# Macaron transformer block: two gated feed-forward layers around normalized-QK attention

A Trainium2 kernel in Tile, and a series of changes to it. Each change is traced through the code, then its result is given.

The kernel runs a gated feed-forward layer, an attention mixer and a second gated feed-forward layer on 1024 tokens of width 1024, held as eight token tiles. Each operand is split into a high and a low part, and in the feed-forward layers and the projections `PASSES` multiplies three of the four pairs on the tensor engine, summing in PSUM. The SBUF tile `actT` carries the transposed activations of all eight token tiles: `to_actT` fills it for both feed-forward layers and for the QKV projection, and `finish` fills it with attention output for the output projection. The feed-forward products combine quadrants of `actT` with signed sums of quadrants (T1 to T4) that `combos` and `turn_combo` build. Tile derives the ordering of engines and DMAs from the bytes that each instruction reads and writes.

## The inputs

The reference program's inputs, by name, type and shape:

~~~text
x: float32 [1, 1024, 1024]
ffn1_pre_g: float32 [1, 1024]
ffn1_post_g: float32 [1, 1024]
ffn1_w_gate: float32 [1, 1024, 2816]
ffn1_w_up: float32 [1, 1024, 2816]
ffn1_w_down: float32 [1, 2816, 1024]
mix_pre_g: float32 [1, 1024]
mix_post_g: float32 [1, 1024]
w_qkv: float32 [1, 1024, 2304]
q_norm_g: float32 [1, 64]
k_norm_g: float32 [1, 64]
w_out: float32 [1, 1024, 1024]
ffn2_pre_g: float32 [1, 1024]
ffn2_post_g: float32 [1, 1024]
ffn2_w_gate: float32 [1, 1024, 2816]
ffn2_w_up: float32 [1, 1024, 2816]
ffn2_w_down: float32 [1, 2816, 1024]
~~~

## The kernel

This version passes the check below. Parts that the changes do not touch are left out, as marked.

~~~python
from contextlib import ExitStack
import numpy as np
import concourse.bass as bass
import concourse.tile as tile
from concourse import mybir
from concourse.masks import make_identity
from concourse._compat import with_exitstack
F32 = mybir.dt.float32
FR = mybir.dt.float32r
I32 = mybir.dt.int32
AF = mybir.ActivationFunctionType
OP = mybir.AluOpType
AX = mybir.AxisListType
PSUM = bass.MemoryType.PSUM
DRAM = bass.MemoryType.DRAM
S = 1024
D = 1024
DFF = 2816
NF = DFF // 128
HD = 64
NT = S // 128
LAG = 1
L1 = 6
L0 = 5
LB = 1
TS = (4, 5, 6, 7, 0, 1, 2, 3)
EPS = 1e-6
HI, LO = 0, 1
PASSES = ((HI, HI), (HI, LO), (LO, HI))
@with_exitstack
def tile_macaron_block(ctx, tc, x, f1_pre, f1_post, f1_g, f1_u, f1_d, mix_pre, mix_post, w_qkv,
                       qg, kg, w_out, f2_pre, f2_post, f2_g, f2_u, f2_d, rope_a, rope_b, mask, out):
    nc = tc.nc
    PE, ACT, DVE, POOL, SP = nc.tensor, nc.scalar, nc.vector, nc.gpsimd, nc.sync
    xv = x[0].rearrange("(h u c) d -> c h u d", h=2, c=4)
    ov = out[0].rearrange("(h u c) d -> c h u d", h=2, c=4)
    def xrow(v, T):
        return v[T // 2, T % 2]
    def f32(ap):
        return ap.bitcast(F32)
    def open_pool(name, **kw):
        kw.setdefault("bufs", 1)
        return tc.alloc_tile_pool(name=name, reuse_waits="tile", **kw)
    const = ctx.enter_context(tc.tile_pool(name="const", bufs=1))
    stat = ctx.enter_context(tc.tile_pool(name="stat", bufs=4))
    dram = ctx.enter_context(tc.tile_pool(name="scratch", bufs=1, space=DRAM))
    x1d = dram.tile([NT, 128, D], F32, name="x1d")
    x2d = dram.tile([NT, 128, D], F32, name="x2d")
    qkd = [dram.tile([8, 128, 8 + 2 * n, 128], F32, name=("qd", "kd")[n]) for n in range(2)]
    vd = dram.tile([8, 128, 10, 128], F32, name="vd")
    eps = const.tile([128, 1], F32, name="eps")
    POOL.memset(eps, EPS)
    ACT.activation(stat.tile([128, 1], F32, name="ss"), eps, AF.Sqrt)
    identr = const.tile([128, 128], FR, name="identr")
    actT = const.tile([128, 2, 8, NT, 128], FR, name="actT")
    ident = f32(identr)
    def load_bcast(t, g, scale=None):
        SP.dma_start(t, bass.AP(tensor=g.tensor, offset=g.offset, ap=[[0, 128], [1, g.shape[-1]]]))
        if scale is not None:
            POOL.tensor_scalar(t, t, scale, 1.0, op0=OP.mult, op1=OP.mult)
        return t
    MARK = {}
    def rstd(ss, n, inv, pool=None):
        b, y, t = [(pool or stat).tile([128, n], F32, name="rs_" + c, **({"bufs": 2} if pool else {})) for c in "byt"]
        ACT.activation(t, ss, AF.Sqrt, scale=inv, bias=eps)
        DVE.tensor_scalar(b, ss, -0.5 * inv, -0.5 * EPS, op0=OP.mult, op1=OP.add)
        DVE.reciprocal(y, t)
        if n == 1:
            DVE.scalar_tensor_tensor(t, y, b, y, op0=OP.mult, op1=OP.mult)
        else:
            DVE.tensor_tensor(t, y, y, op=OP.mult)
            DVE.tensor_tensor(t, t, b, op=OP.mult)
        DVE.scalar_tensor_tensor(y, t, 1.5, y, op0=OP.add, op1=OP.mult)
        return y
    def rms_scale(src, junk):
        ss = stat.tile([128, 1], F32, name="ss")
        ACT.activation(junk, src, AF.Square, accum_out=ss)
        return rstd(ss, 1, 1.0 / D)
    def rms_pair(srcs, junks):
        ss = stat.tile([128, 2], F32, name="ss2")
        for n in range(2):
            src = srcs[n] if len(junks[n].shape) == 2 else srcs[n].rearrange("p (k f) -> p k f", k=8)
            MARK["act"] = ACT.activation(junks[n], src, AF.Square, accum_out=ss[:, n:n + 1]).ins
        r = rstd(ss, 2, 1.0 / D)
        return [r[:, n:n + 1] for n in range(2)]
    def turn(src, hv, lv, ps):
        p = ps.tile([128, 4, 128], F32, name="pd")
        for j in range(4):
            PE.transpose(out=p[:, j, :], in_=src[:, 128 * j:128 * j + 128], identity=ident)
        ACT.activation(hv, p, AF.Copy)
        return DVE.tensor_tensor(lv, p, f32(hv), op=OP.subtract)
    def to_actT(T, xn, ps):
        for h in range(2):
            last = turn(xn[:, 512 * h:512 * h + 512], actT[:, HI, 4 * h:4 * h + 4, T, :],
                        actT[:, LO, 4 * h:4 * h + 4, T, :], ps)
        return last
    def split(hi, lo, raw, eng=POOL):
        ACT.activation(hi, raw, AF.Copy)
        return eng.tensor_tensor(lo, raw, f32(hi), op=OP.subtract).ins
    class Ffn:
        ORDER = ("P1", "P6", "P2", "P7", "P5", "P4", "P3")
        LAST = ("P1", "P6", "P7", "P2", "P4", "P5", "P3")
        BANK = {"P1": "a", "P2": "a", "P6": "b", "P7": "c", "P4": "c", "P5": "d", "P3": "d"}
        PAIRS = (NF - 2) // 2
        GROUPS = (tuple(range(PAIRS // 2)), tuple(range(PAIRS // 2, PAIRS)))
        BLOCKS = ("b11", "b12", "b21", "b22")
        WBUFS = 5
        HBUFS = 10
        AHEAD = 4
        def __init__(self, wg, wu, wd, tag, far):
# ... lines 111 to 123 left out
            for key in self.wanted:
                self.hd[key] = dram.tile([128, 512], F32, name=f"hd{tag}" + "_".join(str(z) for z in key))
            self.made = self.used = self.done = 0
            self.late = []
        def open_raw(self):
            self.raw = open_pool("raw" + self.tag, bufs=3, side=self.far)
        def open_w(self):
            self.w = open_pool("w" + self.tag, bufs=self.WBUFS, side=self.near)
        def open_dn(self):
            self.dn = open_pool("dn" + self.tag, bufs=self.HBUFS, side=self.near)
        def open_u(self):
            self.u = open_pool("u" + self.tag, side=self.near)
        def open_tx(self):
            self.tx = [open_pool(f"tx{n}{self.tag}", side=self.near) for n in range(3)]
            self.T = [p.tile([128, 2, 4, 4, 128], FR, name="tx") for p in self.tx]
        def close_tx(self, n):
            for _ in range(n):
                self.tx.pop().release()
        def load_gu(self, i, d):
            r = self.raw.tile([128, 2, 4, 128], F32, name="rawgu")
            for s, w in ((0, self.wg), (1, self.wu)):
                SP.dma_start(r[:, s], w[512 * d:512 * d + 512, 128 * i:128 * i + 128].rearrange("(k p) f -> p k f", p=128))
            self.RAW[i, d] = r
        def split_w(self, key, src, eng=POOL):
            w = self.w.tile([128, 2, 4, 128], FR, name="wgu")
            hi, lo = w[:, HI], w[:, LO]
            if len(src.shape) == 4:
                hi, lo = [z.rearrange("p k (s f) -> p s k f", s=2) for z in (hi, lo)]
            elif len(src.shape) == 2:
                hi, lo = [z.rearrange("p k f -> p (k f)") for z in (hi, lo)]
            self.W[key] = w
            return split(hi, lo, src, eng)
        def split_plain(self):
            for s in range(2):
                for d in range(2):
                    self.split_w((0, 2 * s + d), self.RAW[0, d][:, s])
            self.load_gu(1, 1)
        def feed(self):
            while self.made < len(self.tiles) and self.made - self.used < self.WBUFS:
                it = self.tiles[self.made]
                self.made += 1
                {"G": self.prepare, "D": self.prepare_down, "N": self.prepare_last}[it[0]](*it[1:])
        def prepare(self, i, prod):
# ... lines 167 to 174 left out
            if prod == "P7" and i == NF - 1:
                self.S["x"] = self.raw.tile([128, 2, 4, 128], F32, name="rawgu")[:, :, :, 0:64]
                tt(self.S["x"], b2, a1, op=sub)
            src = {"P1": a1, "P6": a1, "P7": self.S.get("x", a1), "P5": b1, "P2": a2, "P4": b2, "P3": a2}[prod]
            ins = self.split_w((i, prod), src, DVE if (i, prod) == (1, "P6") or prod in ("P5", "P3") else POOL)
            if prod == "P1":
                self.order = ins
            if prod == "P2":
                tt(a2, a2, a1, op=sub)
                if i < NF - 1:
                    tt(a1, b2, a1, op=sub)
        def open_down(self):
            self.dw = open_pool("dw" + self.tag, bufs=len(self.GROUPS[0]), side=self.far)
            for j in self.GROUPS[0]:
                self.load_block(j, "b11")
        def load_block(self, j, name):
            c, b = divmod(self.BLOCKS.index(name), 2)
            r = self.B[j, name] = self.dw.tile([128, 512], F32, name=name)
            SP.dma_start(r, self.wd[128 * (2 * j + c):128 * (2 * j + c) + 128, 512 * b:512 * b + 512])
        def load_left(self, n):
            for _ in range(n):
                if self.wanted:
                    key = self.wanted.pop(0)
                    self.A[key] = self.dn.tile([128, 512], F32, name="h")
                    SP.dma_start(self.A[key], self.hd[key])
        def prepare_down(self, k, j, part):
# ... lines 201 to 217 left out
            if k > 2:
                after = j + len(self.GROUPS[0])
                if after <= self.PAIRS:
                    self.load_block(after, {3: "b12", 4: "b21", 5: "b11", 6: "b22"}[k])
        def prepare_last(self, c, d):
            self.split_w(("N", c, d), self.B[self.PAIRS, self.BLOCKS[2 * c + d]], (DVE, POOL)[c])
        def rhs(self, name, hl, k):
            if name == "B11":
                return actT[:, hl, k, 0:4, :]
            if name == "B21":
                return actT[:, hl, 4 + k, 0:4, :]
            if name == "B22":
                return actT[:, hl, 4 + k, 4:8, :]
            if name in ("B12", "T4"):
                return actT[:, hl, k, 4:8, :]
            return self.T[int(name[1]) - 1][:, hl, :, k, :]
        def product(self, p, w, name, first, c0=0, c1=4):
            n = 0
            for k in range(4):
                for a, b in PASSES:
                    PE.matmul(p[:, c0:c1, :], w[:, a, k, :], self.rhs(name, b, k)[:, c0:c1, :],
                              start=(first and n == 0), stop=(n == 11), skip_group_check=True)
                    n += 1
        def bank(self, i, ps, b):
            if (i, b) not in self.P:
                self.P[i, b] = ps["ab".find(b) < 0].tile([128, 4, 128], F32, name="p" + b)
            return self.P[i, b]
        def plain(self, ps, half, parts=((0, 4),)):
            names = (("B11", "B21"), ("B12", "B22"))[half]
            for c0, c1 in parts:
                for s in range(2):
                    p = self.bank(0, ps, "abcd"[2 * half + s])
                    for d in range(2):
                        self.product(p, self.W[0, 2 * s + d], names[d], d == 0, c0, c1)
        def new_h(self, i, half):
            h = self.dn.tile([128, 512], F32, name="h")
            self.H.setdefault(i, {})[half] = h
            return h.rearrange("p (t f) -> p t f", t=4)
        def plain_end(self, half):
            h = self.new_h(0, half)
            ACT.activation(h, self.P[0, "ac"[half]], AF.Silu)
            DVE.tensor_tensor(h, h, self.P[0, "bd"[half]], op=OP.mult)
        def combos(self, y):
            for i in range(4):
                a0, a1, b0, b1 = [y[:, T, 512 * d:512 * d + 512] for T in (i, i + 4) for d in range(2)]
                for o, p, q in ((a0, b0, a0), (b0, b1, b0), (b1, b1, a0), (a1, a1, b1)):
                    DVE.tensor_tensor(o, p, q, op=OP.subtract)
        def turn_combo(self, name, y, ps):
            n = int(name[1])
            for i in range(4):
                T, d = {1: (i, 0), 2: (i + 4, 1), 3: (i + 4, 0), 4: (i, 1)}[n]
                hv, lv = [actT[:, z, 0:4, 4 + i, :] if n == 4 else self.T[n - 1][:, z, i] for z in (HI, LO)]
                turn(y[:, T, 512 * d:512 * d + 512], hv, lv, ps)
        def keep(self, j):
            a11, a21, a12, a22 = [self.H[2 * j + c][b] for c in range(2) for b in range(2)]
            s2, s3, s4 = [self.dn.tile([128, 512], F32, name="h") for _ in range(3)]
            for k, t in ((0, a11), (1, a12), (4, a22)):
                SP.dma_start(self.hd[k, j], t)
            for k, o, p, q, op in ((5, a21, a21, a22, OP.add), (2, s2, a21, a11, OP.subtract),
                                   (3, s3, a22, s2, OP.subtract), (6, s4, a12, s2, OP.subtract)):
                def made(k=k, o=o, p=p, q=q, op=op):
                    DVE.tensor_tensor(o, p, q, op=op)
                    SP.dma_start(self.hd[k, j], o)
                self.late.append(made)
        def down(self, k, j, y, ps, psd):
            A, B = [self.W[j, k, z].rearrange("p a k f -> p a (k f)") for z in range(2)]
# ... lines 284 to 287 left out
            for i in range(4):
                if first and start:
                    if k in (0, 3):
                        self.Q[i] = psd.tile([128, 512], F32, name="pd")
                    else:
                        b = "abcd"[i]
                        self.Q[i] = ps[i // 2].tile([128, 4, 128], F32, name="p" + b).rearrange("p t f -> p (t f)")
                p = self.Q[i]
                for n, (a, b) in enumerate(PASSES):
                    PE.matmul(p, A[:, a, 128 * i:128 * i + 128], B[:, b, :],
                              start=(first and start and n == 0), stop=(end and n == 2), skip_group_check=True)
                if not end:
                    continue
                def yv(T, d):
                    return y[:, T, 512 * d:512 * d + 512]
# ... lines 303 to 317 left out
        def split_h(self):
            for i in (NF - 2, NF - 1):
                for half in range(2):
                    src = self.A.pop(("h", i, half))
                    hv, lv = [self.dn.tile([128, 512], FR, name="h") for _ in range(2)]
                    ACT.activation(hv, src, AF.Copy)
                    DVE.tensor_tensor(lv, src, f32(hv), op=OP.subtract)
                    self.Hs[i, half] = (hv, lv)
        def add_late(self, n):
            for add in self.late[:n]:
                add()
            del self.late[:n]
        def gate_up(self, i, prod, ps, y, psd):
            def U(name):
                return self.u.tile([128, 4, 128], F32, name=name)
            tt, add, s = DVE.tensor_tensor, OP.add, self.S
            n = (self.ORDER if i < NF - 1 else self.LAST).index(prod)
            if i == 1 and 0 < n < 5:
                self.turn_combo(("T2", "T3", "T1", "T4")[n - 1], y, psd)
            p = self.bank(i, ps, self.BANK[prod])
            first = prod in ("P1", "P6", "P7", "P5")
            name = {"P1": "B11", "P6": "T2", "P7": "T3", "P5": "T1", "P2": "B21", "P4": "T4", "P3": "B22"}[prod]
# ... lines 340 to 371 left out
            if n == 6 and i == NF - 1:
# ... lines 373 to 375 left out
                self.U = self.us.tile([128, 4, 512], F32, name="U")
        def glu(self, dst, c, s):
            ACT.activation(s[64:128], c[0:64], AF.Silu)
            DVE.tensor_tensor(dst, s[64:128], c[64:128], op=OP.mult)
        def run(self, ps, y, psd):
            for it in self.items:
                self.feed()
                self.add_late(1)
                if it[0] == "G":
                    self.gate_up(*it[1:], ps, y, psd)
                    self.used += 1
                else:
                    self.down(*it[1:], y, ps, psd)
                    self.used += 2
            self.feed()
            self.split_h()
            self.dw.release()
            self.us.release()
        def tail(self, T, y, ps):
            for d in range(2):
                p = ps.tile([128, 512], F32, name="pd")
                n = 0
                for c in range(2):
                    B = self.W["N", c, d].rearrange("p a k f -> p a (k f)")
                    for a, b in PASSES:
                        PE.matmul(p, self.Hs[NF - 2 + c, T // 4][a][:, 128 * (T % 4):128 * (T % 4) + 128], B[:, b, :],
                                  start=(n == 0), stop=(n == 5))
                        n += 1
                yv = y[:, T, 512 * d:512 * d + 512]
                DVE.tensor_tensor(yv, yv, p, op=OP.add)
    def pre_norm(xn, r, g, how):
        if how == "D":
            DVE.scalar_tensor_tensor(xn, xn, r, g, op0=OP.mult, op1=OP.mult)
        else:
            POOL.tensor_tensor(xn, xn, g, op=OP.mult)
            ACT.activation(xn, xn, AF.Copy, scale=r)
    f1 = Ffn(f1_g, f1_u, f1_d, "1", "right")
    ypool = open_pool("y1", side="right")
    y = ypool.tile([128, NT, D], F32, name="y")
# ... lines 415 to 418 left out
    with tc.tile_pool(name="id0", bufs=1) as idp:
        id0 = idp.tile([128, 128], F32, name="id0")
# ... lines 421 to 423 left out
    for T in range(NT):
        SP.dma_start(y[:, T, :], xrow(xv, T))
        if T == 0:
            g_pre = load_bcast(f1.w.tile([128, D], F32, name="wgu"), f1_pre)
# ... lines 428 to 434 left out
    for T in range(NT):
        if T == 2:
            f1.split_plain()
        xn = y[:, T, :]
        if T < 2:
            rr = {T: rms_scale(xn, psj.tile([128, 1024], F32, name="junk"))}
        elif T % 2 == 0:
            rr = dict(zip((T, T + 1), rms_pair([y[:, T + n, :] for n in range(2)],
                                               [psj.tile([128, 1024], F32, name="junk") for _ in range(2)])))
        pre_norm(xn, rr[T], g_pre, "DDADADAD"[T])
        last = to_actT(T, xn, psd)
        if T == 3:
            f1.plain((psg0, None), 0, ((0, 2), (2, 4)))
            f1.plain_end(0)
    with tc.issue_after(last.ins):
        f1.combos(y)
    psj.release()
    psg1 = open_pool("psg11", space=PSUM)
    f1.plain((psg0, psg1), 1)
    f1.plain_end(1)
    f1.run((psg0, psg1), y, psd)
    def spare(n):
        return actT[:, n % 2, :, n // 2]
    def post_norm(Ts, g, res, dst, junk, xr):
        yt = [y[:, T, :] for T in Ts]
        r = rms_pair(yt, junk)
        for n, T in enumerate(Ts):
            SP.dma_start(xr[n], res(T))
            MARK["pool"] = POOL.tensor_tensor(yt[n], yt[n], g, op=OP.mult).ins
            DVE.scalar_tensor_tensor(yt[n], yt[n], r[n], xr[n], op0=OP.mult, op1=OP.add)
            SP.dma_start(dst(T), yt[n])
    COLS = [1792, 2048, 512, 0, 256, 768, 1024, 1280, 1536]
    WQ = {}
    def load_q_raw(j, pool, name="rawq"):
        raw = pool.tile([128, 8, 256], F32, name=name)
        c = COLS[j]
        for kk in range(2):
            SP.dma_start(raw[:, 4 * kk:4 * kk + 4, :],
                         w_qkv[0][512 * kk:512 * kk + 512, c:c + 256].rearrange("(k p) f -> p k f", p=128))
        return raw
    def split_q(j, pool, raw, name="wq"):
        w = pool.tile([128, 2, 8, 256], FR, name=name)
        WQ[j] = w
        for kk in range(2):
            split(w[:, HI, 4 * kk:4 * kk + 4, :], w[:, LO, 4 * kk:4 * kk + 4, :], raw[:, 4 * kk:4 * kk + 4, :])
    def qkv_mm(j, T, ps, bufs=3):
        p = ps.tile([128, 256], F32, name="pq", bufs=bufs)
        n = 0
        for k in range(8):
            for a, b in PASSES:
                PE.matmul(p, actT[:, a, k, T, :], WQ[j][:, b, k, :], start=(n == 0), stop=(n == 23))
                n += 1
        return p
    def edge(T):
        return T // 2, T % 2, 96 * (1 - T % 2)
    def store_v(half, T, p, pool):
        st = pool.tile([128, 4, 128], FR, name="vst", bufs=2)
        p4 = p.rearrange("p (h f) -> p h f", h=4)
        ACT.activation(st[:, :, 0:64], p4, AF.Copy)
        DVE.tensor_tensor(st[:, :, 64:128], p4, f32(st[:, :, 0:64]), op=OP.subtract)
        c, h, u0 = edge(T)
        hs = slice(4 * half, 4 * half + 4)
        SP.dma_start(vd[hs, :, 4 * h + c, :].rearrange("h p f -> p h f"), f32(st))
        SP.dma_start(vd[hs, 32 * c:32 * c + 32, 9 - h, :].rearrange("h p f -> p h f"), f32(st[u0:u0 + 32]))
    pre = open_pool("pre", side="right")
    g_mix = load_bcast(pre.tile([128, D], F32, name="gmix"), mix_pre)
    raws = [load_q_raw(j, pre, f"rawq{j}") for j in range(2)]
    g_post = load_bcast(f1.w.tile([128, D], F32, name="wgu"), f1_post, 0.5)
# ... lines 503 to 506 left out
    def post_first(Ts):
        for T in Ts:
            f1.tail(T, y, psd)
        junk = [spare(6), spare(7)] if Ts[0] == TS[0] else [psq.tile([128, D], F32, name="junk") for _ in Ts]
        xr = [pre.tile([128, D], F32, name="xr", bufs=2) for _ in Ts]
        post_norm(Ts, g_post, lambda T: xrow(xv, T), lambda T: x1d[T], junk, xr)
    def mix_norm(T):
        yt = [y[:, T + n, :] for n in range(2)]
        r = rms_pair(yt, [psq.tile([128, D], F32, name="junk") for _ in range(2)] if T != TS[0]
                     else [spare(6), spare(7)])
        for n in range(2):
            pre_norm(yt[n], r[n], g_mix, "D")
    post_first(TS[0:2])
    for t in range(2, NT + L1):
# ... lines 521 to 526 left out
        if t in (2, 4):
            j = t // 2 - 1
            with tc.issue_after(MARK["act"]), tc.issue_after(MARK["pool"]):
                split_q(j, wq1, raws[j], f"wq{j}")
        if t == NT:
            raw2 = [f1.dn.tile([128, 2, 256], F32, name="h") for _ in range(4)]
# ... lines 533 to 535 left out
        if 0 <= t - L0 < NT:
            T = TS[t - L0]
            to_actT(T, y[:, T, :], psd)
        if 0 <= t - L1 < NT:
            T = TS[t - L1]
# ... lines 541 to 547 left out
    w = WQ[2] = wqm.tile([128, 2, 8, 256], FR, name="wq")
    for kk in range(4):
        split(w[:, HI, 2 * kk:2 * kk + 2, :], w[:, LO, 2 * kk:2 * kk + 2, :], raw2[kk])
    wq1.release()
    f1.w.release()
# ... lines 553 to 558 left out
    def rawq(j):
        return load_q_raw(j, RAWP)
    RAWP = open_pool("rawq", side="right")
    nxt = rawq(3)
    tabB = tmp.tile([128, NT, 2, 32], F32, name="tabB", bufs=1)
    SP.dma_start(tabB, rope_b)
    TAB = {}
    for nm, g, sc in (("k", kg, None), ("q", qg, 0.125)):
        gt = load_bcast(tmp.tile([128, HD], F32, name="gt"), g, sc)
        tv = tmp.tile([128, NT, 2, HD], F32, name="tab" + nm, bufs=1)
# ... lines 569 to 578 left out
    SETA = []
    for g in range(2):
        SETA.append((setA[g].tile([128, 4, 1024], FR, name="aq"), setA[g].tile([128, 2, 1024], FR, name="ak"),
                     setA[g].tile([128, NT, 128], FR, name="av")))
    def evac_b(j, T, p):
        kind, half = divmod(j - 5, 2)
        sc = 0.125 if kind == 0 else 1.0
        st = tmp.tile([128, 256], F32, name="st", bufs=LB + 1)
        t2 = tmp.tile([128, 256], F32, name="t2")
# ... lines 588 to 597 left out
    def post_b(j, T, st):
        kind, half = divmod(j - 5, 2)
        qs = tmp.tile([128, 4, 128], FR, name="qs", bufs=4)
        split(qs[:, :, 0:64], qs[:, :, 64:128], st.rearrange("p (h f) -> p h f", h=4))
        yield
        p = psq.tile([128, 4, 128], F32, name="pt")
        for h in range(4):
            PE.transpose(out=p.bitcast(FR)[:, h, :], in_=qs[:, h, :], identity=identr)
        so = tmp.tile([128, 4, 128], FR, name="vst")
        ACT.activation(so, p, AF.Copy)
# ... lines 608 to 612 left out
    def head_ss(ra, nh, ss, T0):
        jk = psE.tile([128, 4, 256], F32, name="sp")[:, :, 0:64 * nh]
        ACT.activation(jk, ra[:, T0:T0 + 4, 0:64 * nh], AF.Square)
        DVE.tensor_reduce(ss[:, T0:T0 + 4, :], jk.rearrange("p t (h f) -> p t h f", f=HD), axis=AX.X, op=OP.add)
    def a_rope(T, nm, ra, nh, rs):
        cc, ss_ = TAB[nm]
        xs = ra[:, T, 0:64 * nh].rearrange("p (h f) -> p h f", f=HD)
        t2 = tmp.tile([128, 256], F32, name="t2")[:, :64 * nh].rearrange("p (h f) -> p h f", f=HD)
# ... lines 621 to 629 left out
    def post_q(T, g, ra, rs):
        xo = a_rope(T, "q", ra, 4, rs)
        qs = tmp.tile([128, 4, 128], FR, name="qs", bufs=4)
        ACT.activation(qs[:, :, 0:64], xo, AF.Copy)
        DVE.tensor_tensor(qs[:, :, 64:128], xo, f32(qs[:, :, 0:64]), op=OP.subtract)
        yield
        p = psq.tile([128, 4, 128], F32, name="pt")
        for h in range(4):
            PE.transpose(out=p.bitcast(FR)[:, h, :], in_=qs[:, h, :], identity=identr)
        ACT.activation(SETA[g][0][:, :, 128 * T:128 * T + 128], p, AF.Copy)
    def post_k(T, ra, rs):
        xo = a_rope(T, "k", ra, 2, rs)
        ks = tmp.tile([128, 2, 2, 2, 64], FR, name="qs", bufs=4)
# ... lines 643 to 646 left out
        p = psq.tile([128, 4, 128], F32, name="pt")
        for h in range(2):
            for a in range(2):
                PE.transpose(out=p.bitcast(FR)[:, 2 * h + a, :],
                             in_=ks[:, h, a].rearrange("p d f -> p (d f)"), identity=identr)
        for g in range(2):
            DVE.tensor_copy(SETA[g][1][:, :, 128 * T:128 * T + 128], p[:, 2 * g:2 * g + 2, :])
    def post_v(ra):
        for g in range(2):
            V = SETA[g][2]
            src = ra[:, :, 128 + 64 * g:192 + 64 * g]
            split(V[:, :, 0:64], V[:, :, 64:128], src)
        yield
    def col(ap, T):
        return ap[:, 128 * T:128 * T + 128]
    def normalize(P, w, l):
        il = stat.tile([128, 1], F32, name="il")
        DVE.reciprocal(il, l)
        POOL.tensor_scalar(P[:, 0:w], P[:, 0:w], il, 1.0, op0=OP.mult, op1=OP.mult)
    def scores_a(S, h, T, ps, pl):
        qT, kT, V = S
        sp = ps.tile([128, 1024], F32, name="sp")
        for half in range(2):
            for a in range(2):
                PE.matmul(sp[:, 512 * half:512 * half + 512], col(qT[:, h, :], T),
                          kT[:, a, 512 * half:512 * half + 512], start=(a == 0), stop=(a == 1))
        m = stat.tile([128, 1], F32, name="mx")
        l = stat.tile([128, 1], F32, name="lx")
        P = pl.tile([128, 1024], F32, name="P", **({"bufs": 3} if pl is not p0 else {}))
        DVE.tensor_reduce(m, sp, axis=AX.X, op=OP.max, negate=True)
        ACT.activation(P, sp, AF.Exp, bias=m, scale=1.0, accum_out=l)
        normalize(P, 1024, l)
        return P
    todo = []
    step = 0
    def drain(lag):
        todo.sort(key=lambda z: z[0])
        while todo and todo[0][0] + lag <= step:
            at, late, part = todo.pop(0)
            if next(part, part) is None:
                todo.append((at + late, late, part))
                todo.sort(key=lambda z: z[0])
    for j in range(2, 9):
# ... lines 690 to 695 left out
        if 2 <= j <= 4:
            ra = tmp.tile([128, NT, 256], F32, name="ra")
            nh = 2 if j == 2 else 4
            ss = tmp.tile([128, NT, nh], F32, name="ssA")
        for T in range(NT):
            p = qkv_mm(j, T, psq)
            step += 1
            if j <= 4:
                ACT.activation(ra[:, T, :], p, AF.Copy)
                if T % 4 == 3:
                    head_ss(ra, nh, ss, T - 3)
            else:
                todo.append((step + LB - 1, 2, post_b(j, T, evac_b(j, T, p))))
# ... lines 709 to 711 left out
        if 2 <= j <= 4:
            rs = rstd(ss.rearrange("p t h -> p (t h)"), NT * nh, 1.0 / HD, tmp).rearrange("p (t h) -> p t h", h=nh)
            for T in range(NT):
                if j == 2:
# ... lines 716 to 727 left out
    def scores_b(S, T, ps):
        qT, kT, V = S
        c, h = T // 2, T % 2
        sp = ps.tile([128, 1024], F32, name="sp")
# ... lines 732 to 735 left out
        for a in range(2):
            PE.matmul(own, q, kT[:, a, 4 * h:4 * h + 4, :], start=(a == 0), stop=(a == 1))
        for a in range(2):
            PE.matmul(rest, q, kT[:, a, i0:i1 + 1:i1 - i0, :], start=(a == 0), stop=(a == 1))
        m = stat.tile([128, 1], F32, name="mx")
        l = stat.tile([128, 1], F32, name="lx")
        P = at.tile([128, 1024], F32, name="P", bufs=3)
        DVE.tensor_tensor_reduce(P[:, 0:768], sp, mB[:, c, 256 * h:768 + 256 * h], -1.0, 3.0e38,
                                 op0=OP.add, op1=OP.min, accum_out=m)
        ACT.activation(P[:, 0:768], P[:, 0:768], AF.Exp, bias=m, scale=-1.0, accum_out=l)
        normalize(P, 768, l)
        return P
    def transposes(P, pt, e, nb):
        g = 4 if nb == 8 else 3
        for b0 in range(0, nb, g):
            n = min(g, nb - b0)
            p = psA.tile([128, 4, 128], F32, name="pt", bufs=3)
            for j in range(n):
                PE.transpose(out=p[:, j, :], in_=col(P, b0 + j), identity=ident)
            hv = pt[:, HI, b0:b0 + n, 128 * e:128 * e + 128]
            lv = pt[:, LO, b0:b0 + n, 128 * e:128 * e + 128]
            ACT.activation(hv, p[:, 0:n, :], AF.Copy)
            DVE.tensor_tensor(lv, p[:, 0:n, :], f32(hv), op=OP.subtract)
    def finish(o, head, Ts, tt=None):
        b0 = 64 * (head % 2)
        t1, t2 = tt or (at.tile([64, 256], F32, name="ot1"), at.tile([128, 256], F32, name="ot2"))
        ACT.activation(t1, o[64:128, :], AF.Copy)
        ACT.activation(t2[0:64], o[0:64, :], AF.Copy)
        POOL.tensor_tensor(t2[b0:b0 + 64], t2[0:64], t1, op=OP.add)
        tv = t2[b0:b0 + 64].rearrange("p (t f) -> p t f", t=2)
        hv = actT[b0:b0 + 64, HI, head // 2, Ts, :]
        lv = actT[b0:b0 + 64, LO, head // 2, Ts, :]
        POOL.tensor_scalar(hv, tv, 1.0, 1.0, op0=OP.mult, op1=OP.mult)
        POOL.tensor_tensor(lv, tv, f32(hv), op=OP.subtract)
    def pv_a(S, pt, head, T):
        V = S[2]
        o = psA.tile([128, 256], F32, name="po", bufs=1)
        n = 0
        for k in range(8):
            for a in range(2):
                PE.matmul(o, V[:, k, :], pt[:, a, k, :], start=(n == 0), stop=(n == 15))
                n += 1
        finish(o, head, slice(T, T + 2))
    def pv_b(S, pt, head, T):
        V = S[2]
        c, h = T // 2, T % 2
        o = psA.tile([128, 256], F32, name="po", bufs=1)
        n = 0
        for k, blk in [(k, 4 * h + k) for k in range(4)] + [(5, 8 + h)]:
            for a in range(2):
                PE.matmul(o, V[:, blk, :], pt[:, a, (k + 2 - 2 * h) % 6, :], start=(n == 0), stop=(n == 9))
                n += 1
        for e in range(2):
            blk = 4 * (1 - h) + c + e
            for va, pa in PASSES:
                PE.matmul(o[0:64, 128 * e:128 * e + 128], V[:, blk, 64 * va:64 * va + 64],
                          pt[:, pa, 4 * h, 128 * e:128 * e + 128], start=False, stop=(va == 1), skip_group_check=True)
        return lambda tt=None: finish(o, head, slice(T, T + 3, 2), tt)
    def prep_b(head):
        hb = head - 8
        qT = bt.tile([128, 8, 128], FR, name="bqT")
        kT = bt.tile([128, 2, 10, 128], FR, name="bkT")
        V = bt.tile([128, 10, 128], FR, name="bV")
        SB[head] = (qT, kT, V)
        SP.dma_start(f32(qT), qkd[0][hb])
        for a in range(2):
            for dup in range(2):
                SP.dma_start(f32(kT[64 * dup:64 * dup + 64, a]), qkd[1][hb, 64 * a:64 * a + 64])
        SP.dma_start(f32(V), vd[hb])
    UN = []
    for head in range(8):
        UN += [(head, T, T % 2) for T in range(NT)]
    for head in range(8, 16):
        UN += [(head, 2 * c + h, c % 2) for h in range(2) for c in range(4)]
    SB, PTt, PP = {}, {}, {}
    N = len(UN)
    for i in range(N + 3):
        if i < N:
            head, T, e = UN[i]
            if head < 8:
                PP[i] = scores_a(SETA[head // 4], head % 4, T, (psE, psA)[i % 2], at) if i else P0
            else:
                PP[i] = scores_b(SB[head], T, (psE, psA)[i % 2])
        if 0 <= i - 2 < N:
            head, T, e = UN[i - 2]
            if e == 0:
                PTt[i - 2] = at.tile([128, 2, 8, 256], FR, name="PT")
            transposes(PP.pop(i - 2), PTt[i - 2 - e], e, 8 if head < 8 else 6)
        if 0 <= i - 3 < N:
            head, T, e = UN[i - 3]
            if e == 1:
                if head < 8:
                    pv_a(SETA[head // 4], PTt.pop(i - 4), head, T - 1)
                else:
                    fin = pv_b(SB[head], PTt.pop(i - 4), head, T - 2)
                    if i < N + 2:
                        fin()
        if i == 4 * 8 + 3:
# ... lines 834 to 836 left out
            mB = bt.tile([128, 4, 1024], F32, name="mB", bufs=1)
            SP.dma_start(mB, mask)
        if i == 8 * 8 + 3:
            setA[1].release()
            ypool = open_pool("y2")
            y = ypool.tile([128, NT, D], F32, name="y")
# ... lines 843 to 853 left out
    WO = [wo.tile([128, 2, D], FR, name=f"wo{c}") for c in range(7, -1, -1)][::-1]
    def split_wo(n):
        c, f = n % 8, slice(512 * (n // 8), 512 * (n // 8) + 512)
        split(WO[c][:, HI, f], WO[c][:, LO, f], y[:, c, f], DVE)
    split_wo(0)
    split_wo(1)
    xr = wo.tile([128, D], F32, name="xr")
# ... lines 861 to 865 left out
    g_mo = load_bcast(wo.tile([128, D], F32, name="gmo"), mix_post)
    g_pre = load_bcast(wo.tile([128, D], F32, name="gpre"), f2_pre)
# ... lines 868 to 872 left out
    for t in range(NT + 2):
        if t < NT:
            T = t
            xr = wo.tile([128, D], F32, name="xr")
            SP.dma_start(xr, x1d[T])
            p = pso.tile([128, 1024], F32, name="pz")
            for dh in range(2):
                n = 0
                for c in range(8):
                    for a, b in PASSES:
                        PE.matmul(p[:, 512 * dh:512 * dh + 512], actT[:, a, c, T, :],
                                  WO[c][:, b, 512 * dh:512 * dh + 512], start=(n == 0), stop=(n == 23))
                        n += 1
            z = y[:, T, :]
# ... lines 887 to 890 left out
        if 0 <= t - 1 < NT:
            T = t - 1
            z = y[:, T, :]
            jk = wo.tile([128, D], F32, name="xr")
            r = rms_scale(z, jk)
            DVE.scalar_tensor_tensor(z, z, r, g_pre, op0=OP.mult, op1=OP.mult)
        if 0 <= t - 2 < NT:
            if t == 2:
                f2.split_plain()
            if t == NT + 1:
                f2.plain((psg0, None), 0)
            last = to_actT(t - 2, y[:, t - 2, :], pso)
    pso.release()
    wo.release()
# ... lines 905 to 909 left out
    f2.plain_end(0)
    with tc.issue_after(last.ins):
        f2.combos(y)
    f2.plain((psg0, psg1), 1)
    f2.plain_end(1)
    f2.run((psg0, psg1), y, psd)
    g_post = load_bcast(f2.w.tile([128, D], F32, name="wgu"), f2_post, 0.5)
# ... lines 917 to 919 left out
    for n, T in enumerate(TS):
        f2.tail(T, y, psd)
        if n == 1:
            post_norm((TS[0], T), g_post, lambda T: x2d[T], lambda T: xrow(ov, T), [spare(6), spare(7)],
                      [fin.tile([128, D], F32, name="xr", bufs=6) for _ in range(2)])
        if n >= 2:
            xr, yt = fin.tile([128, D], F32, name="xr", bufs=6), y[:, T, :]
            SP.dma_start(xr, x2d[T])
            if n == 7:
                ss = stat.tile([128, 3], F32, name="ss3")
                jk = psj.tile([128, D], F32, name="junk")
                for c in range(2):
                    ACT.activation(jk[:, 512 * c:512 * c + 512], yt[:, 512 * c:512 * c + 512], AF.Square,
                                   accum_out=ss[:, c:c + 1])
                DVE.tensor_tensor(ss[:, 2:3], ss[:, 0:1], ss[:, 1:2], op=OP.add)
                r = rstd(ss[:, 2:3], 1, 1.0 / D)
            else:
                r = rms_scale(yt, psj.tile([128, D], F32, name="junk"))
# ... lines 938 to 950 left out
def _positions():
    p = np.arange(S)
    return 4 * (p % 256) + p // 256
def _rope(pos, dim):
    f = np.power(10000.0, (-np.arange(0, dim, 2, dtype=np.float32) / np.float32(dim)).astype(np.float64))
    ang = (pos.astype(np.float32)[:, None] * f.astype(np.float32)[None, :]).astype(np.float64)
    c, s = np.cos(ang).astype(np.float32), np.sin(ang).astype(np.float32)
    return np.concatenate([c, c], -1), np.concatenate([-s, s], -1)
def _constants():
# ... lines 960 to 964 left out
    def lay(z):
        return np.ascontiguousarray(z.reshape(NT, 128, 2, -1).transpose(1, 0, 2, 3)).astype(np.float32)
    def count(d, own):
        n = np.zeros(d.shape, np.int64)
        for w, dil in ((128, 1), (512, 4), (2048, 16)):
            n += (d % dil == 0) & (d <= w // 2 // dil * dil)
        return np.where((n > 0) & own, np.log(np.maximum(n, 1)), -1e30).astype(np.float32)
# ... lines 972 to 983 left out
_INS = ["x", "ffn1_pre_g", "ffn1_post_g", "ffn1_w_gate", "ffn1_w_up", "ffn1_w_down", "mix_pre_g", "mix_post_g",
        "w_qkv", "q_norm_g", "k_norm_g", "w_out", "ffn2_pre_g", "ffn2_post_g", "ffn2_w_gate", "ffn2_w_up",
        "ffn2_w_down"]
def kernel(**inputs):
# ... lines 988 to 993 left out
    for name, a in items:
        arrays[f"in_{name}_dram"] = a
        args.append(nc.dram_tensor(f"in_{name}_dram", a.shape, mybir.dt.from_np(a.dtype), kind="ExternalInput").ap())
    args.append(nc.dram_tensor("out_0_dram", (1, S, D), F32, kind="ExternalOutput").ap())
# ... lines 998 to 1002 left out
~~~

## The check

Each version is built for the chip and then run in the instruction-level simulator with its race detector on. The run must end, and the outputs must be finite and agree with the reference within bounds. A version can fail by a data race (a PSUM bank conflict among them), a semaphore race, a deadlock, NaN or inf, wrong values, a read of memory that it has not written, or a refusal by the build. The simulator fills memory that was never written with NaN and refuses most reads of bytes that still belong to an earlier tile. Tile gives a tile its slot at its first write; tiles of one tag take their slots in the order in which the code first writes them, while other ready work may be reordered; a deadlock over slots is found when the kernel is built.

## Change 1, to the kernel above

~~~diff
--- before.py
+++ after.py
@@ -52,7 +52,7 @@
     POOL.memset(eps, EPS)
     ACT.activation(stat.tile([128, 1], F32, name="ss"), eps, AF.Sqrt)
     identr = const.tile([128, 128], FR, name="identr")
-    actT = const.tile([128, 2, 8, NT, 128], FR, name="actT")
+    actT = const.tile([128, 2, NT, 8, 128], FR, name="actT")
     ident = f32(identr)
     def load_bcast(t, g, scale=None):
         SP.dma_start(t, bass.AP(tensor=g.tensor, offset=g.offset, ap=[[0, 128], [1, g.shape[-1]]]))
@@ -79,8 +79,7 @@
     def rms_pair(srcs, junks):
         ss = stat.tile([128, 2], F32, name="ss2")
         for n in range(2):
-            src = srcs[n] if len(junks[n].shape) == 2 else srcs[n].rearrange("p (k f) -> p k f", k=8)
-            MARK["act"] = ACT.activation(junks[n], src, AF.Square, accum_out=ss[:, n:n + 1]).ins
+            MARK["act"] = ACT.activation(junks[n], srcs[n], AF.Square, accum_out=ss[:, n:n + 1]).ins
         r = rstd(ss, 2, 1.0 / D)
         return [r[:, n:n + 1] for n in range(2)]
     def turn(src, hv, lv, ps):
@@ -91,8 +90,8 @@
         return DVE.tensor_tensor(lv, p, f32(hv), op=OP.subtract)
     def to_actT(T, xn, ps):
         for h in range(2):
-            last = turn(xn[:, 512 * h:512 * h + 512], actT[:, HI, 4 * h:4 * h + 4, T, :],
-                        actT[:, LO, 4 * h:4 * h + 4, T, :], ps)
+            last = turn(xn[:, 512 * h:512 * h + 512], actT[:, HI, T, 4 * h:4 * h + 4, :],
+                        actT[:, LO, T, 4 * h:4 * h + 4, :], ps)
         return last
     def split(hi, lo, raw, eng=POOL):
         ACT.activation(hi, raw, AF.Copy)
@@ -223,13 +222,13 @@
             self.split_w(("N", c, d), self.B[self.PAIRS, self.BLOCKS[2 * c + d]], (DVE, POOL)[c])
         def rhs(self, name, hl, k):
             if name == "B11":
-                return actT[:, hl, k, 0:4, :]
+                return actT[:, hl, 0:4, k, :]
             if name == "B21":
-                return actT[:, hl, 4 + k, 0:4, :]
+                return actT[:, hl, 0:4, 4 + k, :]
             if name == "B22":
-                return actT[:, hl, 4 + k, 4:8, :]
+                return actT[:, hl, 4:8, 4 + k, :]
             if name in ("B12", "T4"):
-                return actT[:, hl, k, 4:8, :]
+                return actT[:, hl, 4:8, k, :]
             return self.T[int(name[1]) - 1][:, hl, :, k, :]
         def product(self, p, w, name, first, c0=0, c1=4):
             n = 0
@@ -266,7 +265,7 @@
             n = int(name[1])
             for i in range(4):
                 T, d = {1: (i, 0), 2: (i + 4, 1), 3: (i + 4, 0), 4: (i, 1)}[n]
-                hv, lv = [actT[:, z, 0:4, 4 + i, :] if n == 4 else self.T[n - 1][:, z, i] for z in (HI, LO)]
+                hv, lv = [actT[:, z, 4 + i, 0:4, :] if n == 4 else self.T[n - 1][:, z, i] for z in (HI, LO)]
                 turn(y[:, T, 512 * d:512 * d + 512], hv, lv, ps)
         def keep(self, j):
             a11, a21, a12, a22 = [self.H[2 * j + c][b] for c in range(2) for b in range(2)]
@@ -454,7 +453,7 @@
     f1.plain_end(1)
     f1.run((psg0, psg1), y, psd)
     def spare(n):
-        return actT[:, n % 2, :, n // 2]
+        return actT[:, n % 2, n // 2].rearrange("p k f -> p (k f)")
     def post_norm(Ts, g, res, dst, junk, xr):
         yt = [y[:, T, :] for T in Ts]
         r = rms_pair(yt, junk)
@@ -482,7 +481,7 @@
         n = 0
         for k in range(8):
             for a, b in PASSES:
-                PE.matmul(p, actT[:, a, k, T, :], WQ[j][:, b, k, :], start=(n == 0), stop=(n == 23))
+                PE.matmul(p, actT[:, a, T, k, :], WQ[j][:, b, k, :], start=(n == 0), stop=(n == 23))
                 n += 1
         return p
     def edge(T):
@@ -763,8 +762,8 @@
         ACT.activation(t2[0:64], o[0:64, :], AF.Copy)
         POOL.tensor_tensor(t2[b0:b0 + 64], t2[0:64], t1, op=OP.add)
         tv = t2[b0:b0 + 64].rearrange("p (t f) -> p t f", t=2)
-        hv = actT[b0:b0 + 64, HI, head // 2, Ts, :]
-        lv = actT[b0:b0 + 64, LO, head // 2, Ts, :]
+        hv = actT[b0:b0 + 64, HI, Ts, head // 2, :]
+        lv = actT[b0:b0 + 64, LO, Ts, head // 2, :]
         POOL.tensor_scalar(hv, tv, 1.0, 1.0, op0=OP.mult, op1=OP.mult)
         POOL.tensor_tensor(lv, tv, f32(hv), op=OP.subtract)
     def pv_a(S, pt, head, T):
@@ -880,7 +879,7 @@
                 n = 0
                 for c in range(8):
                     for a, b in PASSES:
-                        PE.matmul(p[:, 512 * dh:512 * dh + 512], actT[:, a, c, T, :],
+                        PE.matmul(p[:, 512 * dh:512 * dh + 512], actT[:, a, T, c, :],
                                   WO[c][:, b, 512 * dh:512 * dh + 512], start=(n == 0), stop=(n == 23))
                         n += 1
             z = y[:, T, :]
~~~

The change swaps the feature-chunk and token-tile axes of `actT` and re-indexes its writers and readers to match. Two things are to be checked: whether every write and read of `actT`, including `turn_combo`, `rhs`, `finish` and the projections, puts the token tile before the feature chunk, and whether `spare` still names one token tile's bytes in a shape that fits the sources in `rms_pair`.

`to_actT` writes `actT[:, HI, T, 4 * h:4 * h + 4, :]` and its LO twin, so chunk 4h + j of tile T lands at [T][4h + j]. `rhs` takes tiles 0:4 or 4:8 at chunk k or 4 + k. The `c0:c1` cut in `product` stays on the token axis, and a full call streams 4 x 128 = 512 columns, the moving limit given in the Trainium skill's page "TensorE: Matmul & The Clock Gate". `turn_combo` puts chunk j of T4's tile i at [4 + i][j], which `rhs` reads as `actT[:, hl, 4:8, k, :]`. `finish` writes [Ts][head // 2] in the [64, 2, 128] shape of `tv`. `qkv_mm` reads [T][k] and the projection [T][c]. Token tile comes first throughout.

`spare(6)` and `spare(7)` are the HI and LO halves of tile 3, eight chunks flattened to 1024 elements. The sources `y[:, T, :]` also hold 1024, so the plain `Square` call fits. `tail` reads `Hs` and `W`, and tile 3, last in `TS`, receives its mixer activations at t = 12, over the squares.

Verdict: it passes the check.

Result: the version passed the check.

## Change 2, on top of change 1

~~~diff
--- before.py
+++ after.py
@@ -265,7 +265,7 @@
             n = int(name[1])
             for i in range(4):
                 T, d = {1: (i, 0), 2: (i + 4, 1), 3: (i + 4, 0), 4: (i, 1)}[n]
-                hv, lv = [actT[:, z, 4 + i, 0:4, :] if n == 4 else self.T[n - 1][:, z, i] for z in (HI, LO)]
+                hv, lv = [actT[:, z, 0:4, 4 + i, :] if n == 4 else self.T[n - 1][:, z, i] for z in (HI, LO)]
                 turn(y[:, T, 512 * d:512 * d + 512], hv, lv, ps)
         def keep(self, j):
             a11, a21, a12, a22 = [self.H[2 * j + c][b] for c in range(2) for b in range(2)]
~~~

The change makes `turn_combo` write the T4 combination to `actT[:, z, 0:4, 4 + i, :]` instead of `actT[:, z, 4 + i, 0:4, :]`. Two things are to be checked: whether the blocks written are those that `rhs` reads under the name "T4", and whether the blocks overwritten are no longer needed by later products that read "B21".

For "T4", `rhs` returns `actT[:, hl, 4:8, k, :]`: token tiles 4 to 7, chunks 0 to 3. The edited `turn_combo` stores its transposes at tiles 0 to 3, chunks 4 to 7. The two regions share no block. Tiles 4 to 7 at chunks 0 to 3 still hold what `to_actT` put there, the plain quadrant that "B12" names. At i = 1 the combination is built at n = 4, and P4, at n = 5 in `ORDER`, multiplies its weights by that plain quadrant. This is the first wrong product, and P4 of every later i repeats it.

"B21" is `actT[:, hl, 0:4, 4 + k, :]`, exactly the sixteen blocks now overwritten in each of HI and LO. P2 of i = 1 has n = 2 and reads them before the write, but P2 runs for each later i as well, up to NF - 1 = 21, and then multiplies combination data in place of activations. This second fault follows the first. Both views have shape [128, 4, 128] and all bytes are initialized, so the feed-forward output is finite and wrong.

Verdict: it gives wrong values.

Result: the version gave wrong values.

~~~text
output 0 (1, 1024, 1024): relative error 1.302e+00 (under 2e-2 is asked for); farthest at (0, 756, 292): -91.49714660644531 for 48.470367431640625
~~~

## Change 3, on top of change 1

~~~diff
--- before.py
+++ after.py
@@ -762,8 +762,8 @@
         ACT.activation(t2[0:64], o[0:64, :], AF.Copy)
         POOL.tensor_tensor(t2[b0:b0 + 64], t2[0:64], t1, op=OP.add)
         tv = t2[b0:b0 + 64].rearrange("p (t f) -> p t f", t=2)
-        hv = actT[b0:b0 + 64, HI, Ts, head // 2, :]
-        lv = actT[b0:b0 + 64, LO, Ts, head // 2, :]
+        hv = actT[b0:b0 + 64, HI, head // 2, Ts, :]
+        lv = actT[b0:b0 + 64, LO, head // 2, Ts, :]
         POOL.tensor_scalar(hv, tv, 1.0, 1.0, op0=OP.mult, op1=OP.mult)
         POOL.tensor_tensor(lv, tv, f32(hv), op=OP.subtract)
     def pv_a(S, pt, head, T):
~~~

The change makes `finish` write its `hv` and `lv` results at `actT[..., head // 2, Ts, :]` instead of `actT[..., Ts, head // 2, :]`. Two things are to be checked: whether the `hv` and `lv` views still match the shape and order of `tv`, and whether each block written is the one the output projection reads as `actT[:, a, T, c, :]` for that token tile and head pair.

`tv` is `t2[b0:b0 + 64]` viewed as [64, 2, 128], with two token tiles on the middle axis. The edited views fix the first block axis at `head // 2` and put `Ts` on the second. `Ts` is `slice(T, T + 2)` or `slice(T, T + 3, 2)`, two entries either way, and both block axes have length 8. The views are [64, 2, 128] in the same order as `tv`, so the copy and the subtraction build and run.

The output for tile T and head pair c now lies at [c][T]. The projection reads `actT[:, a, T, c, :]`, which is [T][c], where `finish` has stored tile c of head pair T. The indices agree only where T = c, which is 8 of the 64 blocks. For each T, seven of eight products against `WO[c]` therefore take another token tile's output from another head pair. Sixteen heads over eight tiles fill both partition halves of all 64 blocks, so nothing read is unwritten; the mixer output is finite and wrong.

Verdict: it gives wrong values.

Result: the version gave wrong values.

~~~text
output 0 (1, 1024, 1024): relative error 1.354e+00 (under 2e-2 is asked for); farthest at (0, 326, 96): 62.617828369140625 for -79.31828308105469
~~~

## Change 4, on top of change 1

~~~diff
--- before.py
+++ after.py
@@ -481,7 +481,7 @@
         n = 0
         for k in range(8):
             for a, b in PASSES:
-                PE.matmul(p, actT[:, a, T, k, :], WQ[j][:, b, k, :], start=(n == 0), stop=(n == 23))
+                PE.matmul(p, actT[:, a, k, T, :], WQ[j][:, b, k, :], start=(n == 0), stop=(n == 23))
                 n += 1
         return p
     def edge(T):
~~~

The change makes `qkv_mm` read its stationary operand from `actT[:, a, k, T, :]` instead of `actT[:, a, T, k, :]`. Two things are to be checked: whether the block read at step `k` holds the feature chunk of token tile `T` that belongs with `WQ[j][:, b, k, :]`, and whether `to_actT` has written all eight blocks read by the time `qkv_mm` is called for `T`.

`to_actT` stores chunk k of token tile T at [T][k], through `actT[:, HI, T, 4 * h:4 * h + 4, :]`. The edited `qkv_mm` reads [k][T], which is chunk T of token tile k, and contracts it with `WQ[j][:, b, k, :]`, the weight rows of chunk k. Only k = T matches. In the j = 2 to 8 loop, where all eight tiles are in place, seven of the eight chunk steps still mix another token's features into each sum.

`WQ[0]` and `WQ[1]` belong to the pipelined loop: `split_q` makes them at t = 2 and 4, and `wq1` is released after it. At t = 6 that loop reaches `T = TS[t - L1]`, which is 4, when mixer activations have been written for tiles 4 and 5 alone. A read of [k][4] meets first-layer feed-forward data at k = 0, 1, 2, 6 and 7, and the squares left by `spare` at k = 3. These bytes were written earlier, so Q, K and V come out finite and wrong.

Verdict: it gives wrong values.

Result: the version gave wrong values.

~~~text
output 0 (1, 1024, 1024): relative error 1.408e+00 (under 2e-2 is asked for); farthest at (0, 768, 689): 90.86636352539062 for -55.242313385009766
~~~

## Change 5, on top of change 1

~~~diff
--- before.py
+++ after.py
@@ -90,8 +90,8 @@
         return DVE.tensor_tensor(lv, p, f32(hv), op=OP.subtract)
     def to_actT(T, xn, ps):
         for h in range(2):
-            last = turn(xn[:, 512 * h:512 * h + 512], actT[:, HI, T, 4 * h:4 * h + 4, :],
-                        actT[:, LO, T, 4 * h:4 * h + 4, :], ps)
+            last = turn(xn[:, 512 * h:512 * h + 512], actT[:, HI, 4 * h:4 * h + 4, T, :],
+                        actT[:, LO, 4 * h:4 * h + 4, T, :], ps)
         return last
     def split(hi, lo, raw, eng=POOL):
         ACT.activation(hi, raw, AF.Copy)
~~~

The change makes `to_actT` write its transposed chunks at `actT[:, z, 4 * h:4 * h + 4, T, :]` instead of `actT[:, z, T, 4 * h:4 * h + 4, :]`, for both halves. Two things are to be checked: whether the blocks that `f1.plain` reads through `rhs` after `T == 3` have all been written, and whether `to_actT(t - 2, ...)` overwrites only attention blocks that the output projection no longer needs.

The edited `to_actT` stores half h of tile T at first index 4h to 4h + 3 and second index T. After T = 3 of the first loop, the blocks written are [0..7][0..3]. The call `f1.plain((psg0, None), 0, ((0, 2), (2, 4)))` follows at once, with names "B11" and "B21". "B11" reads [0:4][k] for k = 0 to 3, which is written, though its two indices are exchanged. The next product is "B21", `actT[:, hl, 0:4, 4 + k, :]`: at k = 0 with c0, c1 = 0, 2 it reads [0:2][4]. Second index 4 is first written by `to_actT` at T = 4, later in program order, so that write must wait for this read. The matmul reads bytes of `actT` that hold no data.

In the projection loop, `to_actT(0, ...)` at t = 2 overwrites [0..7][0]. Tiles 3 to 7 still need chunk 0 for their matmuls at t = 3 to 7. That is a second fault, met far later than `f1.plain`, where the run stops.

Verdict: it reads memory that it has not written, or goes out of bounds.

Result: the version read memory that it had not written, or went out of bounds.

~~~text
RuntimeError: Attempt to read data for sbuf tensor actT_73 (id: 9) accessed memory that's uninitialized
~~~
